# A change to a kernel

A Trainium2 kernel in Tile. Each change is traced through the code before it is run; then its result is given, and at the end why.

## The inputs

From the reference program:

~~~python
D_MODEL = 2048
BATCH = 1
SEQ = 512
DEPTH = 1
D_MIX = D_MODEL
HG_DK = 128
HG_DV = 128
HG_WIDTH = D_MIX // 2
HG_HEADS = HG_WIDTH // HG_DV
HG_QK = HG_HEADS * HG_DK
GDN_DK = 128
GDN_DV = 128
GDN_WIDTH = D_MIX - HG_WIDTH
GDN_HEADS = GDN_WIDTH // GDN_DV
GDN_QK = GDN_HEADS * GDN_DK
CONV_K = 4
CHUNK = 64
D_FF = 4 * D_MODEL
N_MOD = 6
EPS = 1e-6
HG_COLS = 2 * HG_QK + 2 * HG_WIDTH
GDN_CONV_CH = 2 * GDN_QK + GDN_WIDTH
GDN_COLS = GDN_CONV_CH + GDN_WIDTH + 2 * GDN_HEADS
IN_COLS = HG_COLS + GDN_COLS
kernel_name = "hybrid_hgrn2_gdn_parallel_heads_adaln"
_drawn_inputs = setup_inputs
def setup_inputs(seed: int = 0) -> dict:
    key = jax.random.key(seed)
    ks = jax.random.split(key, 20)
    f32 = jnp.float32
    nrm = lambda k, s, sc: jax.random.normal(k, s, f32) * sc
    gain = lambda k, s: 1.0 + 0.05 * jax.random.normal(k, s, f32)
    dtv = jnp.exp(jax.random.uniform(ks[13], (DEPTH, GDN_HEADS), f32, np.log(1e-3), np.log(1e-1)))
    return {
        "x": nrm(ks[0], (BATCH, SEQ, D_MODEL), 1.0),
        "c": nrm(ks[1], (BATCH, D_MODEL), 1.0),
        "w_ada": nrm(ks[2], (DEPTH, D_MODEL, N_MOD * D_MODEL), 0.5 * D_MODEL ** -0.5),
        "b_ada": nrm(ks[3], (DEPTH, N_MOD * D_MODEL), 0.02),
        "pre_mix_norm": gain(ks[4], (DEPTH, D_MODEL)),
        "post_mix_norm": gain(ks[5], (DEPTH, D_MODEL)),
        "pre_ffn_norm": gain(ks[6], (DEPTH, D_MODEL)),
        "post_ffn_norm": gain(ks[7], (DEPTH, D_MODEL)),
        "w_in": nrm(ks[8], (DEPTH, D_MODEL, IN_COLS), D_MODEL ** -0.5),
        "hg_lb_logits": nrm(ks[9], (DEPTH + 1, HG_HEADS, HG_DK), 0.5),
        "hg_norm": gain(ks[10], (DEPTH, HG_DV)),
        "gdn_conv_w": nrm(ks[11], (DEPTH, CONV_K, GDN_CONV_CH), CONV_K ** -0.5),
        "gdn_a_log": jnp.log(jax.random.uniform(ks[12], (DEPTH, GDN_HEADS), f32, 1.0, 16.0)),
        "gdn_dt_bias": dtv + jnp.log(-jnp.expm1(-dtv)),
        "gdn_norm": gain(ks[14], (DEPTH, GDN_DV)),
        "w_out": nrm(ks[15], (DEPTH, D_MIX, D_MODEL), D_MIX ** -0.5),
        "w_ff1": nrm(ks[16], (DEPTH, D_MODEL, D_FF), D_MODEL ** -0.5),
        "w_ff2": nrm(ks[17], (DEPTH, D_FF, D_MODEL), D_FF ** -0.5),
    }
def setup_inputs(seed=0):
    import zlib
    import numpy as np
    out = dict(_drawn_inputs(seed))
    spreads = {}
    factors = {'post_mix_norm': 3.543,
     'pre_ffn_norm': 3.63,
     'post_ffn_norm': 3.941,
     'hg_norm': 4.553,
     'gdn_norm': 5.726}
    for name, (base, spread) in spreads.items():
        noise = np.random.default_rng([zlib.crc32(name.encode()), seed]).standard_normal(out[name].shape)
        drawn = base * np.exp(spread * noise) if base else spread * noise
        out[name] = __import__('jax').numpy.asarray(drawn.astype(out[name].dtype))
    for name, factor in factors.items():
        out[name] = (out[name] * factor).astype(out[name].dtype)
    return out
~~~

## The kernel

This version passes the check below. Parts that the changes do not touch are left out, as marked.

~~~python
from contextlib import ExitStack
import concourse.bass as bass
import concourse.tile as tile
from concourse import mybir
from concourse._compat import with_exitstack
from concourse.masks import make_identity
F32 = mybir.dt.float32
F32R = mybir.dt.float32r
I16 = mybir.dt.int16
BF16 = mybir.dt.bfloat16
AF = mybir.ActivationFunctionType
ALU = mybir.AluOpType
P = 128
NADA = 2
ADV = 0.17
LP0 = 7
LP1 = 23
LP2 = 3
LATE = 20
AHEAD = 7
X_IN = 3.0
X_AT = 4
W_AT2 = 8
W_AT = 4
NLAST = 5
SLACK = 1.57
SLACK1 = 1.0
NV = 1
PJ = 3
LOOK = 6
T = 512
D = 2048
KT = D // P
NCH = T // P
NH = 8
DFF = 8192
EPS = 1e-6
GDN0 = 4096
C_HQ, C_HF, C_HI, C_HG = 0, 1024, 2048, 3072
C_GQ, C_GK, C_GV, C_GG, C_AB = 4096, 5120, 6144, 7168, 8192
# ... lines 41 to 43 left out
START_BLOCKS = G0 + H0 + G1 + H1
CUTS = [(0, 2, 0, 16), (2, 2, 0, 16), (4, 2, 0, 8), (6, 2, 0, 8), (4, 4, 8, 16),
        (8, 4, 0, 8), (12, 4, 0, 8), (8, 4, 8, 16), (12, 4, 8, 16)]
START_UNITS = [(k0, nk, START_BLOCKS[i : i + 8 // nk])
               for k0, nk, lo, hi in CUTS for i in range(lo, hi, 8 // nk)]
IN1_COLS = [cc + h * P for h in range(2, NH) for cc in (C_GK, C_GQ, C_GV, C_HF, C_HQ, C_HI, C_GG, C_HG)]
GROUPS = [(0,), (1,)] + [(k, k + 1) for k in range(2, KT, 2)]
SLOTS = [(g, j) for g, kts in enumerate(GROUPS) for j in range(4 * len(kts))]
ADA_REST = (4, 3, 2, 5)
# ... lines 53 to 83 left out
ORDER = (1, 2, 5, 6, 3, 7, 4)
# ... lines 85 to 103 left out
def first_sums(key, t, quarter):
    c, d, e, f = ((key, q, t) for q in ("11", "22", "12", "n"))
    return ([(c, quarter("11", t)), (d, quarter("22", t)), (e, quarter("12", t))],
            [("pool", e, d, e), ("pool", f, c, e)])
# ... lines 108 to 110 left out
        after = jobs[s + 1] if s + 1 < len(jobs) else None
# ... lines 112 to 122 left out
class WeightStream:
    def __init__(self, nc, pool, plan, load_ahead, split_ahead, bufs):
        self.nc, self.pool, self.plan = nc, pool, plan
        self.la, self.sa, self.bufs = load_ahead, split_ahead, bufs
        self.on_get = None
        self.on_load = None
        self.alt = None
        self.pool_l = ()
        self.nl = self.ns = self.ng = 0
        self.raw, self.hl = {}, {}
# ... lines 133 to 164 left out
    def _free(self):
        return self._tag() is not None
    def _load(self):
# ... lines 168 to 174 left out
        if hasattr(pool, "tile"):
            raw = pool.tile([P, 1024], F32, tag=tag, name=f"raw{i}", bufs=nb)
# ... lines 177 to 183 left out
    def _pair(self, i):
        kind = self.pairs.pop(0)
        self.pairs.append(kind)
        if kind is None:
            return (self.pool.tile([P, 1024], F32R, tag="wh", name=f"wh{i}", bufs=self.bufs[1]),
                    self.pool.tile([P, 1024], F32R, tag="wl", name=f"wl{i}", bufs=self.bufs[2]))
        if kind == "2":
            return (self.wide.tile([P, 1024], F32R, tag="wh2", name=f"wh{i}", bufs=1),
                    self.wide.tile([P, 1024], F32R, tag="wl2", name=f"wl{i}", bufs=1))
        w = self.wide.tile([P, 2048], F32R, tag=kind, name=f"w{i}", bufs=1)
        return w[:, :1024], w[:, 1024:]
    def _split(self):
# ... lines 196 to 203 left out
        if not step and len(e) > 2:
            if isinstance(self.alt, list):
                h, lo = self.alt.pop(0)
            else:
                h, lo = (self.alt.tile([P, 1024], F32R, tag=t, name=f"{t}{i}", bufs=e[2]) for t in ("wh", "wl"))
# ... lines 209 to 262 left out
):
    nc = tc.nc
    PSUM = bass.MemoryType.PSUM
# ... lines 266 to 269 left out
    const = ctx.enter_context(tc.tile_pool(name="const", bufs=1))
    big = ctx.enter_context(tc.tile_pool(name="big", bufs=1))
    wpool = ctx.enter_context(tc.tile_pool(name="wpool", bufs=2))
    dram = ctx.enter_context(tc.tile_pool(name="dram", bufs=1, space=bass.MemoryType.DRAM))
    def wrow(W, r, nb):
        return W[r // 256 * 4 + nb], 2
    start_blocks, start_units = START_BLOCKS, START_UNITS
    NB_FF = DFF // P
    RB = 4
    NR = NB_FF // RB
# ... lines 280 to 282 left out
    for i, col in enumerate(IN1_COLS):
        for hf in range(2):
            plan.append((("in1", col, hf), (Wi[len(start_units) + 2 * i + hf], 8)))
    OUT_PAIRS = [8, 0, 10, 2, 12, 4, 14, 6]
    SLOT = dict(zip([r + i for r in OUT_PAIRS for i in (0, 1)], [i for i in range(16) if i % 4] + [0, 4, 8, 12]))
    for nbs in ((0,), (0, 1), (2,), (3,)):
        for i, r in enumerate(OUT_PAIRS):
            for nb in nbs:
                e = (("out", r, nb), wrow(w_out, r * P, nb))
                other = (nb == 3 and i >= 8 - NLAST) or (nb == 0 and len(nbs) == 2 and i > 0)
                plan.append(e + (NLAST,) if other else e)
    for a in range(2):
# ... lines 295 to 297 left out
    def f1_quarter(r):
        return lambda q, t: w_ff1[2 * (RB * r + t + 2 * (int(q[1]) - 1)) + int(q[0]) - 1]
    def f2_quarter(rs, m):
        return lambda q, t: wrow(w_ff2, rs[t] * RB * P + (int(q[0]) - 1) * 256, m + 2 * (int(q[1]) - 1))[0]
    CHUNKS = [(r, r + 1) for r in range(0, NR, 2)]
    for r in range(1, NR):
# ... lines 304 to 310 left out
    psx = ctx.enter_context(tc.tile_pool(name="psx", bufs=1, space=PSUM))
    def bank(tag, name):
        return psx.tile([P, T], F32, tag=tag, name=name, bufs={"pj": PJ, "wg": 5 - PJ}.get(tag, 1))
    clock = [0.0]
    def mm(ps, lhsT, rhs, start=True, stop=True, cost=None, chain=False):
        nc.tensor.matmul(ps, lhsT=lhsT, rhs=rhs, start=start, stop=stop, skip_group_check=chain)
        n = 1
        for k in rhs.shape[1:]:
            n *= k
        if rhs.dtype == F32R:
            clock[0] += max(n, 256) / 512 * 0.2135
        else:
            m = lhsT.shape[1]
            clock[0] += max(n, m) / 512 * 0.87 if cost is None else cost
    def tp(ps, in_):
        nc.tensor.transpose(out=ps, in_=in_, identity=ident)
        clock[0] += 0.107
# ... lines 328 to 330 left out
    ident = const.tile([P, P], F32, name="ident")
    make_identity(nc, ident)
    ones = const.tile([P, P], F32, name="ones")
    nc.gpsimd.memset(ones, 1.0)
    onesr = const.tile([P, P], F32R, name="onesr")
    nc.gpsimd.tensor_copy(out=onesr, in_=ones)
    mhalf = const.tile([P, 16], F32, name="mhalf")
    nc.gpsimd.memset(mhalf, -0.5)
    triu = const.tile([P, P], F32, name="triu")
# ... lines 340 to 342 left out
    stril = const.tile([P, P], BF16, name="stril")
    blk16 = const.tile([P, P], BF16, name="blk16")
    blk16r = const.tile([P, P], F32R, name="blk16r")
    im16 = const.tile([P, 16], F32, name="im16")
    lmask = [const.tile([P, 64], BF16, name=f"lmask{l}") for l in range(6)]
    ident64 = const.tile([P, 64], BF16, name="ident64")
    blk64 = const.tile([P, 64], BF16, name="blk64")
# ... lines 350 to 378 left out
    hH = big.tile([P, KT, T], F32R, tag="hH", name="hH")
    hL = big.tile([P, KT, T], F32R, tag="hL", name="hL")
    vecT = const.tile([P, 114], F32, name="vecT")
    convT = const.tile([P, 96], F32, name="convT")
    c2 = const.tile([P, KT], F32, name="c2")
    sc1 = const.tile([P, KT], F32, name="sc1")
    shm = const.tile([P, KT], F32, name="shm")
    sc1f = const.tile([P, KT], F32, name="sc1f")
    shf = const.tile([P, KT], F32, name="shf")
    hga = const.tile([P, NH], F32, name="hga")
    hgan = const.tile([P, NH], F32, name="hgan")
    hgb = const.tile([P, NH], F32, name="hgb")
    hgb1 = const.tile([P, NH], F32, name="hgb1")
    nwh = const.tile([P, 2], F32, name="nwh")
    la = const.tile([P, NCH, NH], F32, name="la")
    beta = const.tile([P, NCH, NH], F32, name="beta")
    gcum = const.tile([P, NCH, NH], F32, name="gcum")
    eg = const.tile([P, NCH, NH], F32, name="eg")
    ekt = const.tile([P, NCH, NH], F32, name="ekt")
    tl = const.tile([P, NCH, NH], F32, name="tl")
    fold = const.tile([32, 16], F32, name="fold")
    def rsqrt_to(dst, src, scale, eps):
        n = src.shape[1]
        nc.vector.tensor_scalar(out=dst, in0=src, scalar1=scale, scalar2=eps, op0=ALU.mult, op1=ALU.add)
        nc.gpsimd.tensor_tensor(out=dst, in0=dst, in1=mhalf[:, :n], op=ALU.pow)
    def ada_load(alloc, seg, cb, r):
        a = alloc(f"ada{seg}_{cb}_{r}")
        nc.sync.dma_start(out=a, in_=w_ada[2 * len(SLOTS) + (ADA_REST.index(seg) * 4 + cb) * KT + r])
        return a
    def ada_vector(a, ncol, r0, nr, acc, first):
        for r in range(nr):
            av, cv = a[:, r * ncol : (r + 1) * ncol], c2[:, r0 + r : r0 + r + 1]
            if first and r == 0:
                nc.vector.tensor_scalar(out=acc, in0=av, scalar1=cv, scalar2=None, op0=ALU.mult)
            else:
                nc.vector.scalar_tensor_tensor(out=acc, in0=av, scalar=cv, in1=acc, op0=ALU.mult, op1=ALU.add)
    def ada_pool(a, ncol, r0, nr, acc, first, behind=None):
        if behind is not None:
            with tc.issue_after(behind):
                return ada_pool(a, ncol, r0, nr, acc, first)
        dst = acc if first else a
        for r in range(nr):
            s = slice(r * ncol, (r + 1) * ncol)
            nc.scalar.activation(out=dst[:, s], in_=a[:, s], func=AF.Copy, scale=c2[:, r0 + r : r0 + r + 1])
        if not first:
            nc.gpsimd.tensor_tensor(out=acc, in0=a, in1=acc, op=ALU.add)
    def column_sum(ps, i, a, w, start=True, stop=True):
        for g in range(2):
            s = slice(64 * g, 64 * (g + 1))
            mm(ps[s, i, : w.shape[1]], a[:, s], w, start, stop, cost=0.08)
    def total_of(ps, a, aH, aL):
        nc.scalar.copy(out=aH, in_=a)
        nc.vector.tensor_tensor(out=aL, in0=a, in1=aH.bitcast(F32), op=ALU.subtract)
        mm(ps, onesr, aH, True, False)
        mm(ps, onesr, aL, False, True)
    def mm3(ps, aH, aL, bH, bL, start, stop, chain=False):
        mm(ps, aH, bH, start, False, chain=chain)
        mm(ps, aH, bL, False, False, chain=chain)
        mm(ps, aL, bH, False, stop, chain=chain)
    partst = ExitStack()
    part_pool = partst.enter_context(tc.tile_pool(name="part", bufs=1))
    ada_pool_ = partst.enter_context(tc.tile_pool(name="adap", bufs=1))
    mixAst = ExitStack()
    mixA = mixAst.enter_context(tc.tile_pool(name="mixA", bufs=1))
    mixst = ExitStack()
    MIXA = ("up", "z", "th", "kT", "qT", "vT", "gate", "KS", "QP", "hf", "qs", "hv", "hgate")
    pools = {}
    def mt(tag, name, bufs=1, shape=(P, T), dt=F32):
        pool = mixA if tag in MIXA else pools["mix"]
        return pool.tile(list(shape), dt, tag=tag, name=name, bufs=bufs)
    heads = {}
    def conv_silu(u, blk, tag, name, bufs):
        up = mt("up", f"up{name}", 1, (P, T + 3))
        nc.gpsimd.memset(up[:, :3], 0.0)
        nc.scalar.copy(out=up[:, 3:], in_=u)
        z = mt("z", f"z{name}")
        nc.scalar.activation(out=z, in_=u, func=AF.Copy, scale=convT[:, 72 + blk : 73 + blk])
# ... lines 456 to 464 left out
    def gate_of(u, name, tag):
        th = mt("th", f"gth{name}")
        nc.scalar.activation(out=th, in_=u, func=AF.Tanh, scale=0.5)
        g = mt(tag, name)
        nc.vector.scalar_tensor_tensor(out=g, in0=th, scalar=1.0, in1=u, op0=ALU.add, op1=ALU.mult)
        return g
    def gpre(kind, h, u):
        d = heads.setdefault(("g", h), {})
        if kind == C_GK:
            d["k"] = conv_silu(u, 8 + h, "kT", f"kT{h}", 2)
            tokens.add(("gk", h))
        elif kind == C_GQ:
            d["q"] = conv_silu(u, h, "qT", f"qT{h}", 2)
        elif kind == C_GV:
            d["v"] = conv_silu(u, 16 + h, "vT", f"vT{h}", 1)
        else:
            d["g"] = gate_of(u, f"ggate{h}", "gate")
    def hpre(kind, h, u):
# ... lines 483 to 492 left out
        elif kind == C_HQ:
            d["qs"] = mt("qs", f"qs{h}")
            nc.scalar.copy(out=d["qs"], in_=u)
            d["QP"] = mt("QP", f"QP{h}")
            nc.vector.tensor_tensor(out=d["QP"], in0=u, in1=d["f"], op=ALU.mult)
            tokens.add(("hq", h))
        elif kind == C_HI:
            d["v"] = mt("hv", f"hvT{h}")
            nc.scalar.copy(out=d["v"], in_=u)
        else:
            d["g"] = gate_of(u, f"hgate{h}", "hgate")
    partial = {}
    startst = ExitStack()
    sp = startst.enter_context(tc.tile_pool(name="start", bufs=1))
    pools["mix"] = sp
    def sm(name):
        return bank("wh", name)
    craw = sp.tile([P, KT], F32, name="craw")
    nc.sync.dma_start(out=craw, in_=c[0].rearrange("(p r) -> p r", p=P))
    cth = sp.tile([P, KT], F32, name="cth")
    nc.scalar.activation(out=cth, in_=craw, func=AF.Tanh, scale=0.5)
    nc.vector.scalar_tensor_tensor(out=c2, in0=cth, scalar=1.0, in1=craw, op0=ALU.add, op1=ALU.mult)
    nc.vector.tensor_scalar(out=c2, in0=c2, scalar1=0.5, scalar2=None, op0=ALU.mult)
    oT = big.tile([P, 16, T], F32, tag="y", name="xo")
# ... lines 517 to 528 left out
    alog = sp.tile([P, NH], F32, name="alog")
    dtb = sp.tile([P, NH], F32, name="dtb")
    def late_loads():
        nc.sync.dma_start(out=cvr, in_=gdn_conv_w[0].rearrange("j (b n) -> (j b) n", n=P))
        nc.sync.dma_start(out=abraw, in_=Wab.rearrange("p (k n) -> p k n", n=16))
        nc.sync.dma_start(out=alog, in_=gdn_a_log[0].partition_broadcast(P))
        nc.sync.dma_start(out=dtb, in_=gdn_dt_bias[0].partition_broadcast(P))
    def late_consts():
        pv = sm("pv2")
        nc.tensor.transpose(out=pv[:, :96], in_=cvr, identity=ident[:96, :96])
        nc.scalar.copy(out=convT, in_=pv[:, :96])
    pv = sm("pv")
    nc.tensor.transpose(out=pv[:, :114], in_=vec, identity=ident[:114, :114])
    nc.scalar.copy(out=vecT, in_=pv[:, :114])
    b_shm, b_scm, b_shf, b_scf = (vecT[:, i * 16 : (i + 1) * 16] for i in range(4))
    w_pm, w_pf = vecT[:, 64:80], vecT[:, 80:96]
# ... lines 545 to 548 left out
    mx = sp.tile([P, NH], F32, name="mx")
    e0 = sp.tile([P, 2, NH], F32, name="e0")
    nc.vector.tensor_tensor(out=mx, in0=l0, in1=l1, op=ALU.max)
    nc.vector.tensor_tensor(out=e0[:, 0, :], in0=l0, in1=mx, op=ALU.subtract)
    nc.vector.tensor_tensor(out=e0[:, 1, :], in0=l1, in1=mx, op=ALU.subtract)
    nc.scalar.activation(out=e0, in_=e0, func=AF.Exp)
    nc.vector.tensor_tensor(out=mx, in0=e0[:, 0, :], in1=e0[:, 1, :], op=ALU.add)
# ... lines 556 to 561 left out
    ssx2 = sp.tile([P, 2, 4], F32, name="ssx2")
    ssx = sp.tile([P, 4], F32, name="ssx")
    junk = sp.tile([P, 1024], BF16, name="junkx")
    rstd = sp.tile([P, 4], F32, name="rstdx")
    stage = sp.tile([P, 4, T], F32, name="stage")
    R1 = sp.tile([P, T], F32, name="R1")
    xn = [xn4[:, tok, :] for tok in range(4)]
    early = {}
    def x_thread():
# ... lines 571 to 573 left out
        def spread(tok, dg):
            ts = slice(tok * P, (tok + 1) * P)
            mm(pr[:, ts], ones, dg)
            nc.vector.tensor_copy(out=R1[:, ts], in_=pr[:, ts])
        for tok in range(4):
            for hf in range(2):
# ... lines 580 to 582 left out
                nc.scalar.activation(out=junk, in_=xn4[:, tok, hf * 1024 : (hf + 1) * 1024], func=AF.Square,
                                     accum_out=ssx2[:, hf, tok : tok + 1])
                if hf == 0 and tok > 0:
                    spread(tok - 1, dg)
            nc.vector.tensor_tensor(out=ssx[:, tok : tok + 1], in0=ssx2[:, 0, tok : tok + 1],
                                    in1=ssx2[:, 1, tok : tok + 1], op=ALU.add)
            rsqrt_to(rstd[:, tok : tok + 1], ssx[:, tok : tok + 1], 1.0 / D, EPS)
            dg = sp.tile([P, P], F32, tag="dgx", bufs=2, name=f"dgx{tok}")
# ... lines 591 to 597 left out
    for i, bl in enumerate(start_blocks):
# ... lines 599 to 605 left out
        else:
            partial[bl] = part_pool.tile([P, T], F32, tag="part", bufs=6, name=f"part{nm}")
    npp = [0]
    after_get = []
    def src0(*bl):
        return partial[bl] if bl in partial else accs[bl]
# ... lines 612 to 626 left out
        for cb, bl in enumerate(bls):
# ... lines 628 to 651 left out
    gd = dram.tile([NCH * NH, P], F32, name="gd")
    def decay_terms():
# ... lines 654 to 663 left out
        nc.scalar.copy(out=abT, in_=pab[:32, :])
# ... lines 665 to 669 left out
        ab = sp.tile([P, NCH, 16], F32, name="ab")
        nc.vector.tensor_copy(out=ab, in_=pf[:, :64].rearrange("p (c n) -> p c n", c=NCH))
        yy = sp.tile([P, NCH, NH], F32, name="yy")
        ee = sp.tile([P, NCH, NH], F32, name="ee")
# ... lines 674 to 694 left out
        gT = sp.tile([32, P], F32, name="gT")
# ... lines 696 to 701 left out
    STAGE = ["up", "z", "th", "kT", "qT", "kT", "qT", "vT", "gate", "KS", "QP", "hf", "qs", "hv"]
# ... lines 703 to 705 left out
    def on_load(us):
        dma[0] = max(dma[0], clock[0]) + us
    def ada_slot(i):
        g, j = SLOTS[i]
        t = []
        for k in range(2):
            n = (2 * i + k) % (len(STAGE) + NADA)
            name = f"adas{g}_{j}_{k}"
            if n < NADA:
                a = sp.tile([P, 512], F32, tag="adas", bufs=NADA, name=name)
# ... lines 716 to 723 left out
    def ada_thread():
        nl = 0
        for i, (g, j) in enumerate(SLOTS):
# ... lines 727 to 748 left out
            if j == 0:
                sums[g] = [sp.tile([P, n], F32, tag=f"asum{n}", name=f"asum{n}_{g}", bufs=2)
# ... lines 751 to 758 left out
    def x_transposes(ps, kt):
        for tok in range(4):
            tp(ps[:, tok * P : (tok + 1) * P], xn[tok][:, kt * P : (kt + 1) * P])
# ... lines 762 to 809 left out
    def run(recs, fill, wait, slack):
        recs = [[t, 0.0, None] for t in recs]
        while recs or (fill is not None and not wait):
            for t in recs:
                if t[2] is not None and t[2] in tokens:
# ... lines 815 to 836 left out
    def pj(name):
        return bank("pj", name)
    def pw(name, tag="wg"):
        return bank(tag, name).rearrange("p (c n) -> p c n", c=NCH)
    def pwh(name):
        return pw(name, "wh")
    def pq(name, tag="sg"):
        return bank(tag, name)[:, :P]
    def bc(v, n=P):
        return v.unsqueeze(2).broadcast_to([P, NCH, n])
    def halves(ps, lhsT, rhs, gs=(0, 1)):
        for ch in range(NCH):
            for g in gs:
                s = slice(64 * g, 64 * (g + 1))
                mm(ps[s, ch, :64], lhsT(s, ch), rhs(s, ch), cost=0.11 if g == 0 else 0.055)
    def bm(m, n=P):
        return m.unsqueeze(1).broadcast_to([P, NCH, n])
    def c3(t):
        return t.rearrange("p (c n) -> p c n", c=NCH)
    def project(col, out):
        ps = pj(f"pj{col}")
        for hf in range(2):
            wH, wL = ws.get(("in1", col, hf))
            for kk in range(8):
                kt = hf * 8 + kk
                mm3(ps, wH[:, kk, :], wL[:, kk, :], hH[:, kt, :], hL[:, kt, :], kt == 0, kt == KT - 1)
                yield 0
        out.append(ps)
# ... lines 865 to 880 left out
    def gdn_decay(h):
        E = mt("E", f"E{h}", 1, (P, NCH, P))
        nc.sync.dma_start(out=E, in_=gd.rearrange("(c h) n -> h c n", h=NH)[h].partition_broadcast(P))
        heads.setdefault(("g", h), {})["E"] = E
    def gdn_solve(h):
# ... lines 886 to 927 left out
        for x, n, i0 in (("X1", 16, 0), ("X2", 8, 8)):
            XH = mt(x, f"{x}H{h}", 1, (P, NCH, n, 8), F32R)
            XL = mt("ya" if n == 16 else "Ud", f"{x}L{h}", 1, (P, NCH, n, 8), F32R)
# ... lines 931 to 959 left out
    def gdn_rec(h):
# ... lines 961 to 981 left out
        def values():
            pv = pw(f"pvv{h}")
            for ch in range(NCH):
                tp(pv[:, ch, :], vT[:, ch * P : (ch + 1) * P])
            vb = mt("vb", f"vb{h}", 1, (P, NCH, P))
            nc.vector.tensor_tensor(out=vb, in0=pv, in1=bc(rb), op=ALU.mult)
            tokens.add(("v", h))
            d["vb"] = vb
        def queries():
            ssq = mt("ssq", f"ssq{h}", 1, (P, NCH))
            pqq = pw(f"pqq{h}")
            for ch in range(NCH):
                tp(pqq[:, ch, :], qT[:, ch * P : (ch + 1) * P])
            for ch in range(NCH):
                nc.scalar.activation(out=junk, in_=pqq[:, ch, :], func=AF.Square, accum_out=ssq[:, ch : ch + 1])
            rqs = mt("rqs", f"rqs{h}", 1, (P, NCH))
            rsqrt_to(rqs, ssq, 1.0, 4 * EPS)
            nc.vector.tensor_scalar(out=rqs, in0=rqs, scalar1=P ** -0.5, scalar2=None, op0=ALU.mult)
            d["rqs"] = rqs
        for l, extra in ((4, values), (5, queries)):
            py = pw(f"py{h}_{l}")
            halves(py, lambda s, ch: Ap[s, ch, s], lambda s, ch: Ud[s, ch, :])
            Y = mt("ya", f"Y{h}_{l}", 1, (P, NCH, P))[:, :, :64]
# ... lines 1005 to 1018 left out
        U = mt("U", f"U{h}", 1, (P, NCH, P))
        nc.gpsimd.memset(U[64:, :, :64], 0.0)
        nc.scalar.copy(out=U[:64, :, :64], in_=Ud[:64])
        nc.scalar.copy(out=U[64:, :, 64:], in_=Ud[64:])
        py = pw(f"py{h}_6")
        for ch in range(NCH):
            mm(py[:64, ch, :64], Ap[64:, ch, :64], Ud[64:, ch, :])
        Y = mt("ya", f"Y{h}_6", 1, (P, NCH, P))[:, :, :64]
# ... lines 1027 to 1035 left out
        S = None
        for ch in range(NCH):
            cs = slice(ch * P, (ch + 1) * P)
            if ch == 0:
                R = vb[:, 0, :]
            else:
                p1 = pq(f"p1_{h}_{ch}")
                mm(p1, kT[:, cs], S)
                R = mt("R", f"R{h}_{ch}", 2, (P, P))
# ... lines 1045 to 1049 left out
            vn = mt("vn", f"vn{h}_{ch}", 2, (P, P))
            nc.scalar.copy(out=vn, in_=p2)
            yield 1.5
            if ch < NCH - 1:
# ... lines 1054 to 1063 left out
            if ch > 0:
                mm(po[:, 1, :], qT[:, cs], S)
            if ch < NCH - 1:
                S = Sn
# ... lines 1068 to 1075 left out
    def gdn_fin(h):
        yield "gate_g", h
        d = heads.pop(("g", h))
        yield from finish_head(f"g{h}", 8 + h, d["osb"], d["sso"], nwh[:, 1:2], d["g"], d["rqs"])
        tokens.add(("gfin", h))
    def hg_rec(h):
# ... lines 1082 to 1085 left out
        pd = pwh(f"pd{h}")
        halves(pd, lambda s, ch: KS[:, ch * P + s.start : ch * P + s.stop],
               lambda s, ch: qs[:, ch * P + s.start : ch * P + s.stop])
        nc.vector.tensor_tensor(out=hd, in0=pd[:, :, :64], in1=bm(ident64, 64), op=ALU.mult)
        nc.gpsimd.memset(at[64:, :, :64], 0.0)
        yield 0.8
        tot = f
        for l in range(7):
# ... lines 1094 to 1096 left out
            if l < 6:
                halves(pa, lambda s, ch: KS[:, ch * P + s.start : ch * P + s.stop],
                       lambda s, ch: QP[:, ch * P + s.start : ch * P + s.stop])
                nc.vector.copy_predicated(out=hd, mask=bm(lmask[l].bitcast(I16), 64), data=pa[:, :, :64])
            else:
                for ch in range(NCH):
                    mm(pa[:64, ch, :64], KS[:, ch * P : ch * P + 64], QP[:, ch * P + 64 : (ch + 1) * P])
                nc.scalar.copy(out=at[:64, :, 64:], in_=pa[:64, :, :64])
                nc.scalar.copy(out=at[:64, :, :64], in_=hd[:64])
                nc.scalar.copy(out=at[64:, :, 64:], in_=hd[64:])
            tv = tot[:, : 2 * nb].rearrange("p (n two) -> p n two", two=2)
            q4 = QP.rearrange("p (n two b) -> p n two b", two=2, b=b)
# ... lines 1109 to 1120 left out
        vk = mt("hvk", f"hvk{h}", 1, (P, NCH, P))
        nc.scalar.copy(out=vk, in_=pv)
        tokens.add(("hv", h))
        yield 1.56
# ... lines 1125 to 1127 left out
        kk = mt("hkk", f"hk{h}", 1, (P, NCH, P))
        nc.scalar.copy(out=kk[:, : NCH - 1], in_=pk[:, : NCH - 1])
        yield 1.5
        osb = at
        sso = mt("hsso", f"hsso{h}", 1, (P, NCH))
        junk = mt("hjunk", f"hjunk{h}", 1, (P, P), BF16)
        S = None
        for ch in range(NCH):
            cs = slice(ch * P, (ch + 1) * P)
            if ch < NCH - 1:
                p4 = pq(f"hp4_{h}_{ch}", "sh")
# ... lines 1139 to 1147 left out
            if ch > 0:
                mm(po, QP[:, cs], S, False, True)
            if ch < NCH - 1:
                S = Sn
# ... lines 1152 to 1156 left out
    def hg_fin(h):
        yield "gate_h", h
        d = heads.pop(("h", h))
        yield from finish_head(f"h{h}", h, d["osb"], d["sso"], nwh[:, 0:1], d["g"])
        tokens.add(("hfin", h))
    gacc = []
    def ada_tile(name):
        return part_pool.tile([P, T], F32, tag="part", bufs=6, name=name)
    def ada_chunks():
        for seg in (4, 3, 2):
            for cb in range(4):
                for r in range(KT):
                    yield seg, cb, r
    def ada_rest():
        todo = list(ada_chunks())
        tiles = {}
        accs_ = {}
        late = []
        def finish(seg, cb, acc):
            if seg == 2:
                bgt = ada_tile(f"bgt{cb}")[0:1, :]
                nc.sync.dma_start(out=bgt, in_=b_ada[:, 2 * D + cb * 512 : 2 * D + (cb + 1) * 512])
                nc.gpsimd.tensor_tensor(out=acc[0:1, :], in0=acc[0:1, :], in1=bgt, op=ALU.add)
                gacc.append(acc)
                return
            dst, bias = (sc1f, b_scf) if seg == 4 else (shf, b_shf)
            pc = bank("sh", f"pca{seg}_{cb}").rearrange("p (k n) -> p k n", n=64)
            for k in range(4):
                column_sum(pc, k, acc[:, k * P : (k + 1) * P], ones[:, :64])
            ks = slice(4 * cb, 4 * cb + 4)
            nc.vector.tensor_tensor(out=dst[:, ks], in0=pc[:, 0:4, 0], in1=bias[:, ks], op=ALU.add)
            if seg == 4:
                nc.vector.tensor_tensor(out=dst[:, ks], in0=dst[:, ks], in1=w_pf[:, ks], op=ALU.mult)
        for i, (seg, cb, r) in enumerate(todo):
            for s2, c2_, r2 in todo[i : i + LOOK]:
                if (s2, c2_, r2) not in tiles:
                    if r2 == 0:
                        accs_[(s2, c2_)] = ada_tile(f"aacc{s2}_{c2_}")
                    tiles[(s2, c2_, r2)] = ada_load(
                        lambda n: ada_pool_.tile([P, T], F32, tag="ada", bufs=LOOK + 1, name=n),
                        s2, c2_, r2)
            acc = accs_[(seg, cb)]
            ada_pool(tiles.pop((seg, cb, r)), 512, r, 1, acc, r == 0, ws.cast)
            if late and i >= late[0][0]:
                finish(*late.pop(0)[1:])
            if r == KT - 1:
                late.append((i + 5, seg, cb, acc))
            yield
        for e in late:
            finish(*e[1:])
    gfd = dram.tile([1, D], F32, name="gfd")
    mids = []
    def ada_gtf():
        seq = [(cb, r) for cb in range(4) for r in range(KT)]
        queue, late, acc = [], [], None
        def finish(cb, acc):
            cs = slice(cb * 512, (cb + 1) * 512)
            wp = ada_tile(f"wpostf{cb}")
            nc.sync.dma_start(out=wp[0:1, :], in_=post_ffn_norm[0:1, cs])
            ps = bank("wg", f"pgf{cb}")
            gsplit = mids[0].tile([P, 2, T], F32R, tag="xr", bufs=3, name=f"gsplit{cb}")
            total_of(ps, acc, gsplit[:, 0, :], gsplit[:, 1, :])
            nc.vector.tensor_tensor(out=wp[0:1, :], in0=ps[0:1, :], in1=wp[0:1, :], op=ALU.mult)
            nc.sync.dma_start(out=gfd[0:1, cs], in_=wp[0:1, :])
        for i in range(len(seq) + LOOK):
            if i < len(seq):
                queue.append(ada_load(lambda n: ada_pool_.tile([P, T], F32, tag="ada", bufs=LOOK + 1, name=n),
                                      5, *seq[i]))
            if i >= LOOK:
                cb, r = seq[i - LOOK]
                if r == 0:
                    acc = ada_tile(f"aaccf{cb}")
                ada_pool(queue.pop(0), 512, r, 1, acc, r == 0, ws.cast)
                if r == KT - 1:
                    bgt = ada_tile(f"bgf{cb}")[0:1, :]
                    nc.sync.dma_start(out=bgt, in_=b_ada[:, 5 * D + cb * 512 : 5 * D + (cb + 1) * 512])
                    nc.gpsimd.tensor_tensor(out=acc[0:1, :], in0=acc[0:1, :], in1=bgt, op=ALU.add)
                    late.append((i + 4, cb, acc))
            if late and i >= late[0][0]:
                finish(*late.pop(0)[1:])
            yield
        for e in late:
            finish(*e[1:])
    gsteps = ada_gtf()
    steps = ada_rest()
    pace = {"on": False, "n": 0, "done": 0}
    total = sum(1 for e in plan if e[0][0] == "in1") - 12
    def on_get():
        if not pace["on"]:
            return
        pace["n"] += 1
        while pace["done"] * total < pace["n"] * 192:
            pace["done"] += 1
            next(steps, None)
    ws.on_get = on_get
    def gdn_thread():
        for h in range(NH):
            yield "solve", h
            yield "gpre", h
            yield 1.27 * (h == 0)
            yield from gdn_rec(h)
            yield from gdn_fin(h)
    def solve_thread():
        for h in range(NH):
            if h > 0:
                yield "levels", h - 1
            gdn_decay(h)
            yield "gk", h
            yield "started", 0
            yield 3.45
            yield from gdn_solve(h)
    def hg_thread():
        for h in range(NH):
            yield "hq", h
            yield "hpre", h
            yield 3.0
            yield from hg_rec(h)
            yield from hg_fin(h)
    def out_mm(ps, w, r, tok, start, stop):
        ts = slice(tok * P, (tok + 1) * P)
        for i in range(2):
            mm3(ps, oH[:, SLOT[r + i], ts], oL[:, SLOT[r + i], ts], w[0][:, i, :], w[1][:, i, :],
                start and i == 0, stop and i == 1)
    def finish(bls):
        for bl in sorted(bls, key=lambda b: b[2] != C_GG and b[2] in (C_GQ, C_GV)):
            u = src0(*bl)
            if bl[1] == 0:
                (hpre if bl[0] == "h" else gpre)(bl[2], 0, u)
        for key, tok in (((*G0[2],), ("gpre", 0)), ((*G0[3],), ("gate_g", 0)), ((*H0[1],), ("started", 0)),
                         ((*H0[2],), ("hpre", 0)), ((*H0[3],), ("gate_h", 0))):
            if key in bls:
                tokens.add(tok)
    def fill_thread():
        for i, (k0, nk, bls) in enumerate(start_units):
            yield from start_unit(i)
            if k0 + nk < KT:
                continue
            after_get.append(lambda bls=bls: finish(bls))
        while after_get:
            after_get.pop(0)()
        pending = []
        def flush(n):
            while True:
                for p in [p for p in pending if p[0] is None or p[0] in tokens]:
                    pending.remove(p)
                    p[1](*p[2:5])
                    if p[5] is not None:
                        tokens.add(p[5])
                held = [p for p in pending if p[6]]
                if len(held) <= n:
                    return
                yield held[0][0]
# ... lines 1309 to 1316 left out
        for h in range(2, NH):
# ... lines 1318 to 1322 left out
            for need, f, cc, tok in todo:
                yield from flush(PJ - 1)
                out = []
                yield from project(cc + h * P, out)
                pending.append((need, f, cc, h, out.pop(), tok, True))
        yield from flush(0)
        assert not pending
        for _ in steps:
            pass
        ws.on_get = None
        for cb in range(4):
            cs = slice(cb * 512, (cb + 1) * 512)
            wp = ada_tile(f"wpost{cb}")
            nc.sync.dma_start(out=wp, in_=post_mix_norm[0, cs].partition_broadcast(P))
            ps = pj(f"pgw{cb}")
            mm(ps, ones, gacc[cb])
            nc.vector.tensor_tensor(out=gacc[cb], in0=ps, in1=wp, op=ALU.mult)
        def on_get():
            for _ in range(2):
                next(gsteps, None)
        ws.on_get = on_get
        ps3 = [pj(f"pout0_{tok}") for tok in range(3)]
        for i, r in enumerate(OUT_PAIRS):
            for j in (r, r + 1):
                yield ("gfin", j - 8) if r >= 8 else ("hfin", j)
                sl = SLOT[j]
                nc.scalar.copy(out=oH[:, sl, :], in_=oT[:, sl, :])
                nc.vector.tensor_tensor(out=oL[:, sl, :], in0=oT[:, sl, :], in1=oH[:, sl, :].bitcast(F32),
                                        op=ALU.subtract)
            w = ws.get(("out", r, 0))
            for tok in range(3):
# ... lines 1354 to 1356 left out
    after = []
    oH = big.tile([P, 16, T], F32R, tag="hH", name="oH")
    oL = big.tile([P, 16, T], F32R, tag="hL", name="oL")
    ET = mybir.EngineType
# ... lines 1361 to 1366 left out
    pools["mix"] = mixst.enter_context(tc.tile_pool(name="mix", bufs=1))
# ... lines 1368 to 1371 left out
    x2d = dram.tile([T, D], F32, name="x2d")
    gd = [dram.tile([7, P, 2, T], F32, name=f"gd{r}") for r in range(NR)]
    with ExitStack() as st:
        mp = st.enter_context(tc.tile_pool(name="mid", bufs=1))
        ws.alt = mp
        mids.append(mp)
        z = big.tile([P, 4, D], F32, tag="y", name="z")
        ssy = mp.tile([P, 4, 4], F32, name="ssy")
        ssm = mp.tile([P, 2, 4], F32, name="ssm")
        rsm = mp.tile([P, 2, 4], F32, name="rsm")
        junk = mp.tile([P, 1024], BF16, name="junkm")
        def scaled(ps, tok, nb):
            nc.scalar.activation(out=junk[:, :512], in_=ps, func=AF.Square, accum_out=ssy[:, tok, nb : nb + 1])
            nc.vector.tensor_tensor(out=z[:, tok, nb * 512 : (nb + 1) * 512], in0=ps, in1=gacc[nb], op=ALU.mult)
        def post_norm(tok):
            nc.vector.tensor_reduce(out=ssm[:, 0, tok : tok + 1], in_=ssy[:, tok, :],
                                    axis=mybir.AxisListType.X, op=ALU.add)
            rsqrt_to(rsm[:, 0, tok : tok + 1], ssm[:, 0, tok : tok + 1], 1.0 / D, EPS)
        def residual(tok):
            for hf in range(2):
                xr = mp.tile([P, 1024], F32, tag="xr", bufs=3, name=f"xr{tok}_{hf}")
                cs = slice(hf * 1024, (hf + 1) * 1024)
                nc.sync.dma_start(out=xr, in_=xf[tok * P : (tok + 1) * P, cs])
                nc.vector.scalar_tensor_tensor(out=z[:, tok, cs], in0=z[:, tok, cs], scalar=rsm[:, 0, tok : tok + 1],
                                               in1=xr, op0=ALU.mult, op1=ALU.add)
                nc.scalar.activation(out=junk, in_=z[:, tok, cs], func=AF.Square,
                                     accum_out=ssy[:, tok, hf : hf + 1])
            nc.vector.tensor_tensor(out=ssm[:, 1, tok : tok + 1], in0=ssy[:, tok, 0:1], in1=ssy[:, tok, 1:2],
                                    op=ALU.add)
            rsqrt_to(rsm[:, 1, tok : tok + 1], ssm[:, 1, tok : tok + 1], 1.0 / D, EPS)
        def pre_norm(tok):
            dg = mp.tile([P, P], F32, tag="dg", name=f"dg{tok}", bufs=2)
            nc.vector.tensor_scalar(out=dg, in0=ident, scalar1=rsm[:, 1, tok : tok + 1], scalar2=None, op0=ALU.mult)
            if tok == 0:
                after.append(bank("wh", "pr"))
            nc.tensor.matmul(after[1][:, tok * P : (tok + 1) * P], lhsT=ones, rhs=dg, start=True, stop=True)
            nc.sync.dma_start(out=x2d[tok * P : (tok + 1) * P, :], in_=z[:, tok, :])
# ... lines 1409 to 1442 left out
    with ExitStack() as st:
        fp = st.enter_context(tc.tile_pool(name="ff", bufs=1))
        def stage(name, shape=(P, 1024)):
            return fp.tile(list(shape), F32, tag="st", bufs=2, name=name)
        R = fp.tile([P, T], F32, tag="wl2", bufs=1, name="R")
        nc.vector.tensor_copy(out=R, in_=after[1])
        hs = [fp.tile([P, 1024], F32, tag=t, bufs=nb, name=f"hs{t}{i}") for t, nb in (("rc", 4), ("raw2", 3), ("wh2", 1))
              for i in range(nb)]
        PLACE = {1: 0, 2: 1, 4: 2, 3: 3}
        def xbuf(i, q, name):
            return fp.tile([P, 2048], F32R, tag=f"x{i}{q}", bufs=1, name=name)
        x50 = xbuf(5, 0, "wa")
        ws.alt = [(x50[:, :1024], x50[:, 1024:])]
        for kt in range(KT):
# ... lines 1457 to 1460 left out
            if kt == 0:
                hA = big.tile([P, 4, 8, 256], F32R, tag="hH", name="hA")
                hB = big.tile([P, 4, 8, 256], F32R, tag="hL", name="hB")
# ... lines 1464 to 1473 left out
        Y = big.tile([P, 8192], F32, tag="y", name="Y")
        y2 = Y.rearrange("p (t n) -> p t n", t=4)
        nx, ny, nz = [0], [0], [0]
        def xbank(name):
            nx[0] += 1
            return bank(("pj", "pj", "pj", "wh")[(nx[0] - 1) % 4], name)
        def ybank(name):
            return bank("wg", name)
        def zbank(name):
            nz[0] += 1
            return bank(("sg", "sh")[nz[0] % 2], name)
        Yv = Y.rearrange("p (s j n) -> p s j n", s=16, j=2)
        S = Yv[:, 8:12]
        def gslots(r):
            return Yv[:, r % 2 * 4 : r % 2 * 4 + 4]
        def squared(v):
            nc.scalar.activation(out=v, in_=v, func=AF.Square)
        def g_sums(r):
            G = gslots(r)
            nc.vector.tensor_tensor(out=S[:, 0], in0=G[:, 3], in1=G[:, 0], op=ALU.subtract)
            nc.vector.scalar_tensor_tensor(out=S[:, 1], in0=S[:, 0], scalar=-1.0, in1=G[:, 1],
                                           op0=ALU.mult, op1=ALU.subtract)
            nc.vector.tensor_tensor(out=S[:, 2], in0=G[:, 1], in1=G[:, 0], op=ALU.subtract)
            nc.vector.scalar_tensor_tensor(out=S[:, 3], in0=S[:, 1], scalar=-1.0, in1=G[:, 2],
                                           op0=ALU.mult, op1=ALU.subtract)
        def split_to(src, H, L):
            nc.scalar.copy(out=H.bitcast(F32R), in_=src)
            nc.vector.tensor_tensor(out=L.bitcast(F32R), in0=src, in1=H, op=ALU.subtract)
        parts = {}
        def g_split(r, grp):
            G = gslots(r)
# ... lines 1505 to 1515 left out
            H, L = (Yv[:, 12:15], G[:, 1:4]) if r < NR - 1 else (Yv[:, 1:4], Yv[:, 12:15])
# ... lines 1517 to 1519 left out
        def g_store(r, grp):
            for i0, i1, h, v in parts.pop((r, grp)):
                nc.sync.dma_start(out=gd[r][i0:i1, :, h, :].rearrange("s p n -> p s n"),
                                  in_=v.rearrange("p s j n -> p s (j n)"))
        A = {}
        def h_sums():
# ... lines 1526 to 1530 left out
            for kp in range(4):
# ... lines 1532 to 1540 left out
                for i, src, eng in ((5, s1[:, 0], nc.vector), (6, s1[:, 1], nc.vector), (7, s2[:, 0], nc.gpsimd),
                                    (3, s2[:, 1], nc.gpsimd)):
                    H, L = A[i]
# ... lines 1544 to 1546 left out
        def ff1_plain():
            pss_ = [xbank(f"pf0_{j}") for j in range(RB)]
            halves_ = h_sums()
            def part(j, a, w, k):
                q = slice(1, 3) if a else slice(0, 4, 3)
                mm3(pss_[j].rearrange("p (t n) -> p t n", t=2), w[0][:, k, :], w[1][:, k, :], hA[:, q, k, :],
                    hB[:, q, k, :], a == 0 and k == 0, a == 1 and k == 7)
# ... lines 1554 to 1568 left out
            G = gslots(0)
# ... lines 1570 to 1579 left out
        def ff1(r):
            G = gslots(r)
            xs = [xbank(f"px{r}_{u}") for u in range(2)]
            ys, es = [None] * 2, [stage(f"e{r}_{u}", (P, 4, 256)) for u in range(2)]
            for idx, i in enumerate(ORDER):
# ... lines 1585 to 1590 left out
                if r == NR - 1:
                    if idx == 4:
                        n2 = [fp.tile([P, 2048], F32, tag=t, bufs=1, name=f"n2{t}") for t in ("x51", "x61")]
# ... lines 1594 to 1596 left out
                    if idx == 6:
                        g_split(r, 1)
                        n3 = fp.tile([P, 2048], F32, tag="x71", bufs=1, name="n3")
# ... lines 1600 to 1635 left out
        def load_c(c, n):
            if c == len(CHUNKS):
                return
            kind, b = ring.pop(0)
            ring.append((kind, b))
            i = ORDER2[n]
            v = xbuf(5, 0, "cx") if kind == "x50" else {"A": hA, "B": hB}[kind][:, b].rearrange("p k n -> p (k n)")
            v = cs_[(c, i)] = v.rearrange("p (h j n) -> p h j n", h=2, j=4)
            for d, r in enumerate(CHUNKS[c]):
                nc.sync.dma_start(out=v[:, :, 2 * d : 2 * d + 2, :].rearrange("p h j n -> p h (j n)").bitcast(F32),
                                  in_=gd[r][SLOT2[i]])
        WHEN = {(0, 0): (0, 5), (0, 2): (0, 6), (0, 4): (1, 0), (0, 6): (1, 1), (1, 1): (1, 2), (1, 3): (1, 3),
# ... lines 1648 to 1705 left out
        ssz = fp.tile([P, 4, 4], F32, name="ssz")
        ssf = fp.tile([P, 4], F32, name="ssf")
        rsf = fp.tile([P, 4], F32, name="rsf")
        xr, Gf, junk, zl = [], [], [], []
        def weigh(tok, nb, eng):
            yv = y2[:, tok, nb * 512 : (nb + 1) * 512]
            nc.scalar.activation(out=junk[0], in_=yv, func=AF.Square, accum_out=ssz[:, tok, nb : nb + 1])
            eng.tensor_tensor(out=yv, in0=yv, in1=Gf[0][:, nb * 512 : (nb + 1) * 512], op=ALU.mult)
        def norm(tok):
            nc.vector.tensor_reduce(out=ssf[:, tok : tok + 1], in_=ssz[:, tok, :], axis=mybir.AxisListType.X, op=ALU.add)
            rsqrt_to(rsf[:, tok : tok + 1], ssf[:, tok : tok + 1], 1.0 / D, EPS)
        def add_norm(tok, i, n, other=False):
            rs = rsf[:, tok : tok + 1]
            cs = slice(i * D // n, (i + 1) * D // n)
            yv = zl[0] if (tok, n, i) == (3, 4, 1) else y2[:, tok, cs]
            xv = xr[tok][2 * i // n][:, i % (n // 2) * D // n : (i % (n // 2) + 1) * D // n]
            if other:
                nc.scalar.activation(out=yv, in_=yv, func=AF.Copy, scale=rs)
                nc.gpsimd.tensor_tensor(out=yv, in0=yv, in1=xv, op=ALU.add)
            else:
                nc.vector.scalar_tensor_tensor(out=yv, in0=yv, scalar=rs, in1=xv, op0=ALU.mult, op1=ALU.add)
            nc.sync.dma_start(out=outf[tok * P : (tok + 1) * P, cs], in_=yv)
        def fetch_x(tok, v):
            xr.append([v[:, :1024], v[:, 1024:]])
            for h in range(2):
                nc.sync.dma_start(out=xr[tok][h], in_=x2d[tok * P : (tok + 1) * P, h * 1024 : (h + 1) * 1024])
        def spot(kind, b):
            return {"A": hA, "B": hB}[kind][:, b].rearrange("p k n -> p (k n)").bitcast(F32)
        def hook(c, m, i, tb=None, ps=None):
            if (c, m) != (len(CHUNKS) - 1, 1):
                return False
            if tb is None:
                if i == 1:
                    assert [k for k, _ in ring[:2]] == ["A", "B"] and cs_[(c, 2)] is not None
                    Gf.append(fp.tile([P, D], F32, tag="x51", bufs=1, name="Gf"))
# ... lines 1741 to 1743 left out
                    tail = fp.tile([P, 1024], F32, tag="rc", bufs=4, name="tail")
# ... lines 1745 to 1792 left out
_INS = ['x', 'c', 'w_ada', 'b_ada', 'pre_mix_norm', 'post_mix_norm', 'pre_ffn_norm', 'post_ffn_norm',
        'w_in', 'hg_lb_logits', 'hg_norm', 'gdn_conv_w', 'gdn_a_log', 'gdn_dt_bias', 'gdn_norm',
        'w_out', 'w_ff1', 'w_ff2']
_OUTS = [((1, 512, 2048), 'float32')]
def kernel(**inputs):
# ... lines 1798 to 1804 left out
    for name in _INS:
        a = _np.ascontiguousarray(by_tiles(name, _np.asarray(inputs[name])))
        arrays[f"in_{name}_dram"] = a
        args.append(nc.dram_tensor(f"in_{name}_dram", a.shape, _mybir.dt.from_np(a.dtype), kind="ExternalInput").ap())
    for i, (shape, dtype) in enumerate(_OUTS):
        dt = _mybir.dt.from_np(_np.dtype(dtype))
        args.append(nc.dram_tensor(f"out_{i}_dram", shape, dt, kind="ExternalOutput").ap())
# ... lines 1812 to 1814 left out
    got = tuple(r.results[0][f"out_{i}_dram"] for i in range(len(_OUTS)))
    return got[0]
~~~

## The check

Each version is built for the chip and then run in the instruction-level simulator with its race detector on. The run must end, and the outputs must be finite and agree with the reference within bounds. A version can fail by a data race, a semaphore race, a deadlock, NaN or inf, wrong values, a read of memory that it has not written, or a refusal by the build. The simulator fills memory that was never written with NaN and refuses most reads of bytes that still belong to an earlier tile. Tile gives a tile its slot at its first write; tiles of one tag take their slots in the order in which the code first writes them, while other ready work may be reordered; a deadlock over slots is found when the kernel is built.

## Change 1, to the kernel above

~~~diff
--- before.py
+++ after.py
@@ -426,9 +426,7 @@
         for g in range(2):
             s = slice(64 * g, 64 * (g + 1))
             mm(ps[s, i, : w.shape[1]], a[:, s], w, start, stop, cost=0.08)
-    def total_of(ps, a, aH, aL):
-        nc.scalar.copy(out=aH, in_=a)
-        nc.vector.tensor_tensor(out=aL, in0=a, in1=aH.bitcast(F32), op=ALU.subtract)
+    def total_of(ps, aH, aL):
         mm(ps, onesr, aH, True, False)
         mm(ps, onesr, aL, False, True)
     def mm3(ps, aH, aL, bH, bL, start, stop, chain=False):
@@ -1209,20 +1207,23 @@
     def ada_gtf():
         seq = [(cb, r) for cb in range(4) for r in range(KT)]
         queue, late, acc = [], [], None
-        def finish(cb, acc):
-            cs = slice(cb * 512, (cb + 1) * 512)
+        def parts(cb, acc):
             wp = ada_tile(f"wpostf{cb}")
-            nc.sync.dma_start(out=wp[0:1, :], in_=post_ffn_norm[0:1, cs])
+            nc.sync.dma_start(out=wp[0:1, :], in_=post_ffn_norm[0:1, cb * 512 : (cb + 1) * 512])
+            g = mids[0].tile([P, 2, T], F32R, tag="gs", bufs=1, name=f"gsplit{cb}")
+            nc.scalar.copy(out=g[:, 0, :], in_=acc)
+            nc.vector.tensor_tensor(out=g[:, 1, :], in0=acc, in1=g[:, 0, :].bitcast(F32), op=ALU.subtract)
+            return wp, g
+        def finish(cb, wp, g):
             ps = bank("wg", f"pgf{cb}")
-            gsplit = mids[0].tile([P, 2, T], F32R, tag="xr", bufs=3, name=f"gsplit{cb}")
-            total_of(ps, acc, gsplit[:, 0, :], gsplit[:, 1, :])
+            total_of(ps, g[:, 0, :], g[:, 1, :])
             nc.vector.tensor_tensor(out=wp[0:1, :], in0=ps[0:1, :], in1=wp[0:1, :], op=ALU.mult)
-            nc.sync.dma_start(out=gfd[0:1, cs], in_=wp[0:1, :])
-        for i in range(len(seq) + LOOK):
+            nc.sync.dma_start(out=gfd[0:1, cb * 512 : (cb + 1) * 512], in_=wp[0:1, :])
+        for i in range(len(seq) + LOOK + 7):
             if i < len(seq):
                 queue.append(ada_load(lambda n: ada_pool_.tile([P, T], F32, tag="ada", bufs=LOOK + 1, name=n),
                                       5, *seq[i]))
-            if i >= LOOK:
+            if queue and i >= LOOK:
                 cb, r = seq[i - LOOK]
                 if r == 0:
                     acc = ada_tile(f"aaccf{cb}")
@@ -1231,12 +1232,14 @@
                     bgt = ada_tile(f"bgf{cb}")[0:1, :]
                     nc.sync.dma_start(out=bgt, in_=b_ada[:, 5 * D + cb * 512 : 5 * D + (cb + 1) * 512])
                     nc.gpsimd.tensor_tensor(out=acc[0:1, :], in0=acc[0:1, :], in1=bgt, op=ALU.add)
-                    late.append((i + 4, cb, acc))
+                    late.append((i + 6, lambda cb=cb, acc=acc: parts(cb, acc)))
             if late and i >= late[0][0]:
-                finish(*late.pop(0)[1:])
+                got = late.pop(0)[1]()
+                if got is not None:
+                    late.append((i + 8, lambda cb=cb, got=got: finish(cb, *got)))
             yield
         for e in late:
-            finish(*e[1:])
+            e[1]()
     gsteps = ada_gtf()
     steps = ada_rest()
     pace = {"on": False, "n": 0, "done": 0}
~~~

### Trace

1. The diff, hunk by hunk.
 - `total_of` loses `a`, the scalar copy and the vector subtract. It keeps two matmuls into `ps`.
 - `finish` in `ada_gtf` is divided. `parts` takes a "part" slot for `wp` and a new tile `g`, tag "gs", bufs=1, F32R [128, 2, 512], in pool `mid`. `finish` takes the "wg" bank.
 - The loop grows from 70 to 77 trips, and the guard becomes `if queue and i >= LOOK`.
 - `late` now holds closures, at i + 6 for `parts` and i + 8 for `finish`. The tail calls `e[1]()`.

2. Does any other printed caller still pass four arguments to `total_of`? The only printed call is `total_of(ps, g[:, 0, :], g[:, 1, :])`, which matches the new signature. The names `parts` and `finish` are local to `ada_gtf`, so the later kernel-level `parts = {}` does not replace them. Closed.

3. Guard, by hand. Loads are appended for i = 0..63 and pops start at i = 6. At i = 6 the queue holds seven tiles, equal to the LOOK + 1 = 7 slots of "ada", and seq[0] is taken. At i = 30, seq[24] = (1, 8) is taken. At i = 69, seq[63] = (3, 15) pops the last tile. At i = 70 the queue is empty, so `seq[64]` is never indexed. Before i = 6 the second condition blocks. No group is skipped.

4. Schedule of `late`. cb 0 ends at i = 21: parts at 27, finish at 35. cb 1 ends at 37: 43 and 51. cb 2 ends at 53: 59 and 67. cb 3 ends at 69: parts at 75, finish due at 83. At most one entry is present at a time, so taking the head is right. `parts` returns a tuple and `finish` returns None, so one follow-up is queued. The lambdas bind `cb`, `acc` and `got` by default arguments, so a later rebinding of `acc` does no harm.

5. Does the generator tail lose the last part? Loop trips end at i = 76, after parts(3) at i = 75. The tail then finds only finish(3) in the list and calls it. Had the tail met a `parts` entry, its result would have been dropped; with 77 trips it does not.

6. Is the tail reached? The plan holds out entries 8 + 16 + 8 + 8 = 40, and `on_get` advances twice per get, giving 80 advances if each entry is fetched. The 77 yields use 77 and the 78th runs the tail, in get 39. The old code needed 71, get 36. The body of `get` and lines 1409 to 1442 are left out, so a clearing of `on_get` is unseen. By the printed counts the margin is two advances, and gfd gets all four column blocks.

7. Is `mids[0]` set before its first use? `fill_thread` sets `on_get` before the first eight gets, which are 16 advances, i = 0..15. The first `parts` is at i = 27, in get 14, after those. The old first use was at i = 25, get 13. So `mids[0]` is used later than before. Closed.

8. Tag "part", six slots. Four are held by `gacc` until `scaled` reads them. First writes in order: aaccf0 (6), bgf0 (21), aaccf1 (22), wpostf0 (27), bgf1 (37), aaccf2 (38), wpostf1 (43), bgf2 (53), aaccf3 (54), wpostf2 (59), bgf3 (69), wpostf3 (75). The order is the old one. wpostf0 meets 4 gacc + aaccf0 + aaccf1 = 6, so its DMA waits for aaccf0. The last readers of aaccf0 are the copy and subtract that follow it in the code, on ScalarE and VectorE. They need the slot of `g`, not `wp`, so no cycle. wpostf0 is held until i = 35, and the next first write is bgf1 at 37, so nothing must be written between its two uses.

9. Tag "gs", one slot. g0 is written at 27 and last read by matmuls at 35; g1 is first written at 43. Similarly 51 before 59 and 67 before 75. Each release comes earlier in code than the next write, and the matmuls at 35 need only g0, `onesr` and a "wg" bank. No cycle inside the helper.

10. Could the "wg" bank close a cycle? There are 5 − PJ = 2 such banks. Finishes move from gets 13, 21, 29, 36 to 18, 26, 34, 39. If output accumulators held both banks across a whole group, pgf would wait, then `g` and `wp`. The group of gets 9 to 24 had pgf0 at get 13 with bgf1 depending on wp0 at get 19, so a long hold there would already have stopped that stream. The last group, gets 33 to 40, now has two finishes instead of one, and its bank choice is left out. No printed line holds "wg" there; `pre_norm` takes "wh". The suspicion remains small and unproved.

11. Data. `acc` is complete before `parts`: the bias add on GpSimd is at i = 21, and the copy at i = 27 reads the same tile, so Tile records the dependency. Both halves of `g` are written before the matmuls: ScalarE writes `g[:, 0, :]`, VectorE reads it as F32 and writes `g[:, 1, :]`. The matmuls read F32R `onesr` and F32R moving operands of 512 columns, one 2 KiB bank. Row 0 of `ps` is the total over all partitions. `wp[0:1]` is written by its DMA before the multiply and then stored to gfd, whose reader is the later Gf phase. The arithmetic is unchanged: hi plus lo of the same sum.

12. Engine legality. The copy and subtract stay in SBUF. The VectorE multiply takes one PSUM input and one SBUF input; the Trainium skill's page on PSUM allows one tensor input from PSUM.

13. Space. "gs" adds 2 × 512 × 4 = 4,096 bytes per partition to `mid`, while "xr" keeps its three 4,096-byte slots for `residual`. Printed parts while `mid` is open: big 98,304, part 12,288, adap 14,336, xr 12,288, gs 4,096, alt wh/wl with NLAST = 5 40,960, junk 2,048, dg 1,024, ssy, ssm and rsm 128. That is 185,472, plus const and the weight pool, whose buffer counts are not printed. The total cannot be formed against the roughly 208 KiB that the Trainium skill's SBUF page gives. A refusal is possible but not shown.

14. Weighing. No certain fault was found. The riskiest new access is the single "gs" slot reused at i = 43, closed by finish(0) at i = 35 through `late.append((i + 8, ...))`. The residual risks, in order, are 4 KiB of space refused at build, then a bank wait in the last output group. The forecast is a pass.

Verdict before the run: it passes the check (chance of passing: 77 in 100).

### Result

The version produced NaN or inf.

~~~text
NonfiniteError: gfd_185 has 65536 nan elements, 25%
~~~

## Trying a fix

The message counts 65,536 NaN elements, 25 percent, for `gfd_185`, so 262,144 in all: 128 x 2,048. That fits a read of `gfd` over 128 partitions with one of four 512-column blocks unwritten. Blocks 0 to 2 are stored at i = 35, 51 and 67. Block 3 is due at 83, so only the tail stores it, after `range(len(seq) + LOOK + 7)` has yielded 77 times: advance 78. The passing kernel's tail ran at advance 71. Step 6 counted 80 advances; likely left-out code stops them before 78. The loop bound set this off. A repair must store block 3 by advance 71, the last point proven reached. Restoring the bound requires the tail to run `parts` and pass its result to `finish`. Shorter lags throughout would give up more of the change. `ada_rest` is drained by `for _ in steps`.

~~~diff
--- before.py
+++ after.py
@@ -1220,5 +1220,5 @@
             nc.vector.tensor_tensor(out=wp[0:1, :], in0=ps[0:1, :], in1=wp[0:1, :], op=ALU.mult)
             nc.sync.dma_start(out=gfd[0:1, cb * 512 : (cb + 1) * 512], in_=wp[0:1, :])
-        for i in range(len(seq) + LOOK + 7):
+        for i in range(len(seq) + LOOK):
             if i < len(seq):
                 queue.append(ada_load(lambda n: ada_pool_.tile([P, T], F32, tag="ada", bufs=LOOK + 1, name=n),
@@ -1240,5 +1240,7 @@
             yield
         for e in late:
-            e[1]()
+            got = e[1]()
+            if got is not None:
+                finish(cb, *got)
     gsteps = ada_gtf()
     steps = ada_rest()
~~~

After i = 69 the only entry is parts(3); advance 71 runs it and then finish(3) with `cb` still 3, so all four blocks are stored. The earlier blocks keep their split and lag. The "gs" slot was last read at 67, and the "part" order is unchanged. No space is added. The remaining risk is pgf2 at get 34 and pgf3 at get 36 competing for a "wg" bank in the last group; each position was built before, though not together. Chance of passing: 91 in 100.

The patched version produced NaN or inf.

~~~text
NonfiniteError: gfd_185 has 65536 nan elements, 25%
~~~

### A second try, on top of the first

The message is unchanged, so the first try's cause was wrong: advance 78 did not make the NaN. One 512-column block, 65,536 of 128 x 2,048, is still unwritten, and it is block 0. `lambda cb=cb, got=got: finish(cb, *got)` is built when `parts` runs, and its default takes the loop's current `cb`, not the finished block's. At i = 27, seq[21] has made `cb` 1; at 43, seq[37] makes it 2; at 59, seq[53] makes it 3. Totals 0, 1 and 2 are therefore stored to blocks 1, 2 and 3, and total 3 to block 3 again. Nothing writes block 0. Step 4 wrongly trusted this binding. A repair must carry the block number from `parts` to `finish` in the loop; in the patched tail `cb` is still 3. Returning it with `wp` and `g` serves both.

~~~diff
--- before.py
+++ after.py
@@ -1214,5 +1214,5 @@
             nc.scalar.copy(out=g[:, 0, :], in_=acc)
             nc.vector.tensor_tensor(out=g[:, 1, :], in0=acc, in1=g[:, 0, :].bitcast(F32), op=ALU.subtract)
-            return wp, g
+            return cb, wp, g
         def finish(cb, wp, g):
             ps = bank("wg", f"pgf{cb}")
@@ -1237,10 +1237,10 @@
                 got = late.pop(0)[1]()
                 if got is not None:
-                    late.append((i + 8, lambda cb=cb, got=got: finish(cb, *got)))
+                    late.append((i + 8, lambda got=got: finish(*got)))
             yield
         for e in late:
             got = e[1]()
             if got is not None:
-                finish(cb, *got)
+                finish(*got)
     gsteps = ada_gtf()
     steps = ada_rest()
~~~

The parts closure binds its own `cb` when the block ends, so `parts` now hands 0, 1, 2 and 3 on, and each total meets its own norm weights and its own columns of `gfd`. Instructions, tiles and banks stay as in the last build, which ran far enough to show the NaN. The tail at advance 71 matches the passing kernel's. What remains is a second fault in the final phase hidden by the NaN, which no printed line suggests. Chance of passing: 95 in 100.

The patched version passed the check.

The run confirms that passing the block number through `parts` removes the NaN; the patched version was not run on a chip. The patch cures the fault. Try 1's "Blocks 0 to 2 are stored at i = 35, 51 and 67" was false: those trips store to blocks 1, 2 and 3. Its "The loop bound set this off" and "so all four blocks are stored" were false too: block 0 stayed unwritten under either bound. Its guess that left-out lines stop the advances before 78 rests on lines that are not printed, and the message does not bear on it: block 3 is already written at i = 67, so the message is the same whether or not advance 78 comes. Its tail hunk stays, unproven alone, and gives up block 3's gap between `parts` and `finish`.

## Why change 1 failed

The rule comes from the code: a default argument takes its value when the lambda is made. The kernel before the change ran `late.append((i + 4, cb, acc))` at the block's own last row, so `cb` was still that block's.

By the code a chip would be harmed too (not run): block 0 would be whatever DRAM held, blocks 1 and 2 would hold their neighbours' products, and block 3 would end with its own if advance 78 is reached, which rests on left-out lines, or else with block 2's product.

The trace in hindsight. Step 4 is wrong: "The lambdas bind `cb`, `acc` and `got` by default arguments, so a later rebinding of `acc` does no harm." It asked only about rebinding after the lambda was made. That suffices for the `parts` lambda, made at i = 21 with seq[15] = (0, 15), but not for the second. Step 4's own trip 27, put through `seq[i - LOOK]` as step 3 had done for other trips, gives (1, 5) and shows the fault.

Step 6's "gfd gets all four column blocks" is false. Step 11's "The arithmetic is unchanged" holds for the sums, but the step did not ask to which columns of `gfd` each product is stored. The advance counts in step 6 recount correctly. The patched version runs its tail at advance 71, so its pass does not test the margin of two.

Two residual risks were named, 4 KiB of space and the "wg" bank wait. The version with change 1 was itself built and ran as far as the NaN, so the space was not refused and no deadlock over slots was found. The patched version keeps the "gs" tile.

To carry over. Where a change makes one deferred closure queue another, evaluate each captured loop variable at the trip in which that closure is made, and list the output slices actually written.
